# A change to a kernel

A Trainium2 kernel in Tile for eight cores. Each change is traced through the code before it is run; then its result is given, and at the end why.

## The inputs

From the reference program:

~~~python
D_MODEL = 1024
BATCH = 1
SEQ = 1024
DEPTH = 1
CHUNK = 64
MEM_LEN = 256
W_A = D_MODEL
CONV_A = 3
W_B = D_MODEL
CONV_B = 31
W_X = D_MODEL
N_HEADS_X = 4
HEAD_DIM_X = W_X // N_HEADS_X
EPS = 1e-6
SPLIT_SIZES = (
    W_A, W_A, W_A, W_A,
    W_B, W_B, W_B,
    W_X, W_X,
    D_MODEL, D_MODEL, D_MODEL,
)
IN_COLS = sum(SPLIT_SIZES)
SPLIT_POINTS = tuple(int(v) for v in np.cumsum(SPLIT_SIZES)[:-1])
kernel_name = "hybrid_shortconv_conformer_memxattn_gated"
_drawn_inputs = setup_float32
def setup_float32(seed: int = 0) -> dict:
    key = jax.random.key(0)
    ks = jax.random.split(key, 20)
    f32 = jnp.float32
    nrm = lambda k, shape: jax.random.normal(k, shape, f32)
    return {
        "x": nrm(ks[0], (BATCH, SEQ, D_MODEL)),
        "mem": nrm(ks[1], (BATCH, MEM_LEN, D_MODEL)),
        "norm_g": 1.0 + 0.02 * nrm(ks[2], (DEPTH, D_MODEL)),
        "w_in": nrm(ks[3], (DEPTH, D_MODEL, IN_COLS)) * D_MODEL ** -0.5,
        "conv_a_w": nrm(ks[4], (DEPTH, CONV_A, W_A)) * CONV_A ** -0.5,
        "w_out_a": nrm(ks[5], (DEPTH, W_A, D_MODEL)) * W_A ** -0.5,
        "conv_b_w": nrm(ks[6], (DEPTH, CONV_B, W_B)) * CONV_B ** -0.5,
        "conv_b_b": 0.02 * nrm(ks[7], (DEPTH, W_B)),
        "ln_b_g": 1.0 + 0.02 * nrm(ks[8], (DEPTH, W_B)),
        "ln_b_b": 0.02 * nrm(ks[9], (DEPTH, W_B)),
        "w_out_b": nrm(ks[10], (DEPTH, W_B, D_MODEL)) * W_B ** -0.5,
        "mem_norm_g": 1.0 + 0.02 * nrm(ks[11], (DEPTH, D_MODEL)),
        "w_kv": nrm(ks[12], (DEPTH, D_MODEL, 2 * W_X)) * D_MODEL ** -0.5,
        "w_out_x": nrm(ks[13], (DEPTH, W_X, D_MODEL)) * W_X ** -0.5,
        "w_o": nrm(ks[14], (DEPTH, D_MODEL, D_MODEL)) * D_MODEL ** -0.5,
        "final_g": 1.0 + 0.02 * nrm(ks[15], (D_MODEL,)),
    }
def setup_float32(seed=0):
    import zlib
    import numpy as np
    out = dict(_drawn_inputs(seed))
    spreads = {}
    factors = {'norm_g': 4.085,
     'conv_b_b': 63.696,
     'ln_b_g': 64.0,
     'ln_b_b': 64.0,
     'mem_norm_g': 34.741,
     'final_g': 8.187}
    for name, (base, spread) in spreads.items():
        noise = np.random.default_rng([zlib.crc32(name.encode()), seed]).standard_normal(out[name].shape)
        drawn = base * np.exp(spread * noise) if base else spread * noise
        out[name] = __import__('jax').numpy.asarray(drawn.astype(out[name].dtype))
    for name, factor in factors.items():
        out[name] = (out[name] * factor).astype(out[name].dtype)
    return out
def setup_inputs():
    return {k: jnp.asarray(v).astype(jnp.bfloat16) for k, v in setup_float32(0).items()}
~~~

## The kernel

This version passes the check below.

~~~python
import numpy as np
from contextlib import ExitStack
import concourse.bass as bass
from concourse import mybir
from concourse.libnrt import (
    PhysicalAddress,
    get_dma_mask_from_physical,
    logical_to_physical_core_id,
)
from concourse.kernels.custom_comms.mesh import (
    tile_mesh_alltoall_device,
)
BF = mybir.dt.bfloat16
FP16 = mybir.dt.float16
F32 = mybir.dt.float32
ACT = mybir.ActivationFunctionType
ALU = mybir.AluOpType
AX = mybir.AxisListType
GROUPS = [list(range(8))]
EPS = 1e-6
ALL = ("core_a", "core_b", "hbm")
C_ID, C_DL, C_PM = 0, 128, 144
C_N = 272
S_N = 8 * 41
def input_shard_spec():
    return {
        "conv_a_w": (None, None, ALL),
        "conv_b_w": (None, None, ALL),
        "conv_b_b": (None, ALL),
    }
def _consts():
    c = np.zeros((128, C_N), np.float32)
    c[:, C_ID : C_ID + 128] = np.eye(128)
    for q in range(128):
        c[q, C_DL + q % 16] = 1.0
        c[q, C_PM + q % 32 : C_PM + 128 : 32] = 1.0 / 1024
    return c
def _shifts():
    c = np.zeros((32, S_N), np.float32)
    for j in range(8):
        for tap in range(31):
            c[tap, j * 41 + 30 - tap + j] = 0.5
        c[31, j * 41 + 40] = 1.0
    return c
def kernel(tc, ins, outs):
    nc = tc.nc
    out = outs[0]
    xrow = ins["x"][0].rearrange("(t p) d -> t p d", p=8)
    w_in = ins["w_in"][0].rearrange("(kb k) n -> k kb n", k=128)
    w_kv = ins["w_kv"][0].rearrange("(kb k) n -> k kb n", k=128)
    consts = nc.inline_tensor(_consts(), name="k_consts")
    shifts = nc.inline_tensor(_shifts(), name="k_shifts")
    with ExitStack() as es:
        cp = es.enter_context(tc.sbuf_pool(name="cp", bufs=1))
        wp = es.enter_context(tc.sbuf_pool(name="wp", bufs=1))
        wk = es.enter_context(tc.sbuf_pool(name="wk", bufs=2))
        dp = es.enter_context(tc.tile_pool(name="dp", bufs=1, space=bass.MemoryType.DRAM))
        pm = es.enter_context(tc.psum_pool(name="pm", bufs=6))
        pt = es.enter_context(tc.psum_pool(name="pt", bufs=2))
        def r2(name, dt=BF, shape=(128, 1024)):
            return cp.tile(list(shape), dt, name=name, tag="r2", bufs=8)
        es.enter_context(tc.manual_schedule())
        def after(late, early):
            tc.add_manual_dep(
                late.ins,
                early.ins.name,
                mybir.DependencyInfo(mybir.DependencyClass.Sync, mybir.DependencyReason.DATA),
                reason="load order",
            )
        pid = nc.sync.partition_id()
        head = pid // 2
        half = nc.vector.partition_id() % 2
        x0 = r2("x0")
        nc.sync.dma_start(out=x0[:], in_=xrow[:, bass.ds(pid, 1), :].rearrange("t o d -> t (o d)"))
        mt = []
        for i in range(2):
            t = r2(f"mt{i}")
            nc.sync.dma_start(out=t[:], in_=ins["mem"][0, i * 128 : (i + 1) * 128, :])
            mt.append(t)
        cst = cp.tile([128, C_N], F32, name="cst")
        gs = cp.tile([16, 128], BF, name="gs")
        nc.scalar.dma_start(out=cst[:], in_=consts[:, :])
        nc.scalar.dma_start(out=gs[0:8, :], in_=ins["norm_g"][0].rearrange("(r c) -> r c", c=128))
        nc.scalar.dma_start(out=gs[8:16, :], in_=ins["mem_norm_g"][0].rearrange("(r c) -> r c", c=128))
        sht = cp.tile([32, S_N], F32, name="sht")
        small = cp.tile([64, 128], BF, name="small")
        wz = cp.tile([32, 8, 8, 128], BF, name="wz", tag="big", bufs=1)
        nc.vector.memset(small[:], 0.0)
        ones_f = cp.tile([128, 128], F32, name="ones_f")
        nc.gpsimd.memset(ones_f[:], 1.0)
        nhalf = cp.tile([128, 1], F32, name="nhalf")
        nc.gpsimd.memset(nhalf[:], -0.5)
        warm = cp.tile([128, 1], F32, name="warm")
        nc.gpsimd.tensor_tensor(warm[:], ones_f[:, 0:1], nhalf[:], ALU.pow)
        nc.gpsimd.dma_start(out=small[0:31, :], in_=ins["conv_b_w"][0])
        nc.gpsimd.dma_start(out=small[31:32, :], in_=ins["conv_b_b"][:, :])
        nc.gpsimd.dma_start(out=small[32:35, :], in_=ins["conv_a_w"][0])
        nc.gpsimd.dma_start(out=small[35:43, :], in_=ins["ln_b_g"][0].rearrange("(r c) -> r c", c=128))
        nc.gpsimd.dma_start(out=small[43:51, :], in_=ins["ln_b_b"][0].rearrange("(r c) -> r c", c=128))
        nc.gpsimd.dma_start(out=sht[:], in_=shifts[:, :])
        def load_sec(sec, name, behind=None):
            t = wp.tile([128, 8, 128], BF, name=name, tag="ws", bufs=6)
            d = nc.sync.dma_start(out=t[:], in_=w_in[:, :, bass.ds(pid * 128 + sec * 1024, 128)])
            if behind is not None:
                after(d, behind)
            return t
        def load4(src, name, behind=None):
            t = wp.tile([128, 8, 256], BF, name=name, tag="w4", bufs=12)
            d = nc.sync.dma_start(out=t[:], in_=src)
            if behind is not None:
                after(d, behind)
            return t
        wkk = load4(w_kv[:, :, bass.ds(head * 256, 256)], "wkk")
        wkv = load4(w_kv[:, :, bass.ds(head * 256 + 1024, 256)], "wkv")
        ones_bf = cp.tile([128, 128], BF, name="ones_bf")
        nc.gpsimd.memset(ones_bf[:], 1.0 / 1024.0)
        xg = cp.tile([128, 8, 132], BF, name="xg")
        nc.gpsimd.memset(xg[:, :, 0:4], 0.0)
        nc.vector.memset(wz[:, 0:4], 0.0)
        ident = cp.tile([128, 128], FP16, name="ident")
        nc.vector.tensor_copy(ident[:], cst[:, C_ID : C_ID + 128])
        identb = cp.tile([128, 128], BF, name="identb")
        nc.vector.tensor_copy(identb[:], cst[:, C_ID : C_ID + 128])
        delta = cp.tile([128, 16], BF, name="delta")
        nc.vector.tensor_copy(delta[:], cst[:, C_DL : C_DL + 16])
        def bank():
            return pm.tile([128, 512], F32, name="ps_m", tag="ps_m")
        ps_g = bank()
        nc.tensor.matmul(ps_g[:, 0:16], lhsT=gs[:, :], rhs=identb[0:16, 0:16], start=True, stop=True)
        gcol = cp.tile([128, 16], F32, name="gcol")
        nc.vector.tensor_copy(gcol[:], ps_g[:, 0:16])
        def sumsq(src):
            junk = wk.tile([128, 1024], BF, name="junk", tag="junk", bufs=2)
            ss = wk.tile([128, 1], F32, name="ss", tag="ss", bufs=4)
            nc.scalar.activation(junk[:], src[:], ACT.Square, accum_out=ss[:])
            v = wk.tile([128, 1], F32, name="rs_v", tag="rs_v", bufs=4)
            nc.vector.tensor_scalar(v[:], ss[:], 1024.0 * EPS, None, ALU.add)
            return v
        def rstd(v):
            r = wk.tile([128, 1], F32, name="rs_r", tag="rs_r", bufs=4)
            nc.gpsimd.tensor_tensor(r[:], v[:], nhalf[:], ALU.pow)
            return r
        def transposed(src, r):
            dg = wk.tile([128, 128], FP16, name="dg", tag="dg", bufs=2)
            nc.vector.tensor_scalar(dg[:], ident[:], r[:], 32.0, ALU.mult, ALU.mult)
            pss = []
            for q in range(2):
                ps = bank()
                for k in range(4):
                    kb = q * 4 + k
                    nc.tensor.matmul(
                        ps[:, k * 128 : (k + 1) * 128],
                        lhsT=src[:, kb * 128 : (kb + 1) * 128],
                        rhs=dg[:],
                        start=True,
                        stop=True,
                    )
                pss.append(ps[:].rearrange("p (k t) -> p k t", k=4))
            return pss
        def gains(c, q, n):
            return gcol[:, c + q * 4 : c + q * 4 + 4].unsqueeze(2).to_broadcast([128, 4, n])
        uT = cp.tile([128, 2, 8, 8, 64], FP16, name="uT")
        memT = cp.tile([128, 8, 256], FP16, name="memT")
        mine = cp.tile([128, 2, 8, 64], FP16, name="mine")
        def put_x(pss, hh):
            for q in range(2):
                last = nc.vector.tensor_tensor(
                    mine[:, hh, q * 4 : q * 4 + 4, :],
                    pss[q][:, :, hh * 64 : (hh + 1) * 64],
                    gains(0, q, 64),
                    ALU.mult,
                )
            return last
        def put_m(pss, i):
            for q in range(2):
                nc.vector.tensor_tensor(
                    memT[:, q * 4 : q * 4 + 4, i * 128 : (i + 1) * 128], pss[q], gains(8, q, 128), ALU.mult
                )
        flat = [uT[:, hh].rearrange("p r k t -> p r (k t)") for hh in range(2)]
        with tc.collective(replica_groups=GROUPS, shared_outs=flat, sems=2) as cc:
            rx = rstd(sumsq(x0))
            px = transposed(x0, rx)
            rm0 = rstd(sumsq(mt[0]))
            put_x(px, 0)
            pm0 = transposed(mt[0], rm0)
            sent = put_x(px, 1)
            incs = []
            for hh in range(2):
                if hh == 1:
                    rm1 = rstd(sumsq(mt[1]))
                incs.append(
                    cc.remote_dma_broadcast_einops(
                        flat[hh],
                        mine[:, hh].rearrange("p k t -> p (k t)"),
                        remote_sem=cc.sems[hh],
                        repeat="R p f -> S p R f",
                    )
                )
            for hh in range(2):
                cc.wait_inc(cc.sems[hh], incs[hh], acquire=[flat[hh]])
        wgate = load_sec(5, "wgate", sent)
        wval = load_sec(4, "wval")
        wq = load4(w_in[:, :, bass.ds(head * 256 + 7 * 1024, 256)], "wq")
        wzb = load_sec(6, "wzb")
        wzx = load4(w_in[:, :, bass.ds(head * 256 + 8 * 1024, 256)], "wzx")
        put_m(pm0, 0)
        pm1 = transposed(mt[1], rm1)
        put_m(pm1, 1)
        shift = cp.tile([32, 8, 41], BF, name="shift")
        nc.vector.tensor_copy(shift[:], sht[:].rearrange("k (j n) -> k j n", j=8))
        nc.scalar.copy(wz[:, 4:8], wz[:, 0:4])
        def urhs(kb, h):
            return uT[:, h, :, kb, :]
        def proj(w, m0, rhs, ps):
            for kb in range(8):
                nc.tensor.matmul(
                    ps, lhsT=w[:, kb, m0 : m0 + 128], rhs=rhs(kb), start=(kb == 0), stop=(kb == 7)
                )
        v3 = "p (r t) -> p r t"
        def sec(w, h):
            ps = bank()
            proj(w, 0, lambda kb: urhs(kb, h), ps[:].rearrange(v3, r=8))
            return ps
        kT = cp.tile([128, 2, 256], FP16, name="kT")
        vm = cp.tile([128, 2, 256], BF, name="vm")
        psk = bank()
        psv = bank()
        for j in range(2):
            proj(wkk, j * 128, lambda kb: memT[:, kb, :], psk[:, j * 256 : (j + 1) * 256])
        nc.vector.tensor_copy(kT[:], psk[:].rearrange("p (j m) -> p j m", j=2))
        for j in range(2):
            for kb in range(8):
                nc.tensor.matmul(
                    psv[:, j * 256 : (j + 1) * 256],
                    lhsT=memT[:, kb, j * 128 : (j + 1) * 128],
                    rhs=wkv[:, kb, :],
                    start=(kb == 0),
                    stop=(kb == 7),
                )
        nc.vector.tensor_copy(vm[:], psv[:].rearrange("p (j m) -> p j m", j=2))
        for j in range(8):
            nc.gpsimd.tensor_copy(
                wz[:, :, j, j * 16 : (j + 1) * 16], small[0:32, :].rearrange("k (g c) -> k g c", g=8)
            )
        ps_s = bank()
        nc.tensor.matmul(ps_s[:, 0:64], lhsT=small[:, :], rhs=identb[0:64, 0:64], start=True, stop=True)
        colw = cp.tile([128, 64], F32, name="colw")
        nc.vector.tensor_copy(colw[:], ps_s[:, 0:64])
        ps_v = bank()
        for g in range(8):
            for j in range(8):
                nc.tensor.matmul(
                    ps_v[:, g * 41 : (g + 1) * 41],
                    lhsT=wz[:, g, j, :],
                    rhs=shift[:, j, :],
                    start=(j == 0),
                    stop=(j == 7),
                )
        vv = cp.tile([128, 8, 41], F32, name="vv")
        nc.vector.tensor_copy(vv[:], ps_v[:, 0:328].rearrange("p (g n) -> p g n", g=8))
        tm = cp.tile([128, 8, 40, 16], BF, name="tm", tag="b10", bufs=2)
        for g in range(8):
            nc.gpsimd.tensor_tensor(
                tm[:, g],
                vv[:, g, 0:40].unsqueeze(2).to_broadcast([128, 40, 16]),
                delta[:].unsqueeze(1).to_broadcast([128, 40, 16]),
                ALU.mult,
            )
        uh = cp.tile([128, 8, 8, 64], FP16, name="uh")
        nc.vector.tensor_copy(
            uh[:].rearrange("p r k t -> p (r k t)"),
            uT[:].rearrange("p h r k t -> p (h r k t)")[:, bass.ds(half * 4096, 4096)],
        )
        yb_in = r2("yb_in", shape=(128, 8, 128))
        for h in range(2):
            psg = sec(wgate, h)
            psv = sec(wval, h)
            tg = wk.tile([128, 512], F32, name="tg", tag="tf", bufs=2)
            nc.scalar.activation(tg[:], psg[:], ACT.Tanh, scale=0.5)
            nc.vector.scalar_tensor_tensor(
                yb_in[:, :, h * 64 : (h + 1) * 64],
                tg[:].rearrange(v3, r=8),
                1.0,
                psv[:].rearrange(v3, r=8),
                ALU.add,
                ALU.mult,
            )
        scr = dp.tile([128, 1024], BF, name="scr")
        nc.sync.dma_start(out=scr[:], in_=yb_in[:].rearrange("p r t -> p (r t)"))
        for j in range(8):
            eng = nc.gpsimd if j in (1, 4, 6) else nc.sync
            eng.dma_start(
                out=xg[j * 16 : (j + 1) * 16, :, 4:132],
                in_=scr[:].rearrange("(g c) (j t) -> j c g t", g=8, j=8)[j],
            )
        wga = load_sec(9, "wga")
        wgb = load_sec(10, "wgb")
        wgx = load_sec(11, "wgx")
        wc = load_sec(1, "wc")
        qT = r2("qT", FP16, (128, 2, 512))
        for j in range(2):
            ps = bank()
            proj(wq, j * 128, lambda kb: uh[:, :, kb, :], ps[:].rearrange(v3, r=8))
            nc.scalar.activation(qT[:, j, :], ps[:], ACT.Copy, scale=1.0 / 16.0)
        sax = cp.tile([128, 8, 5, 128], BF, name="sax", tag="b10", bufs=2)
        for h in range(2):
            ps = sec(wzb, h)
            nc.scalar.activation(sax[:, :, 0, h * 64 : (h + 1) * 64], ps[:].rearrange(v3, r=8), ACT.Silu)
        mx = cp.tile([128, 4], F32, name="mx")
        sm = cp.tile([128, 4], F32, name="sm")
        rc = cp.tile([128, 4], F32, name="rc")
        pr = r2("pr", shape=[128, 4, 256])
        pT = r2("pT", shape=[128, 2, 512])
        for i2 in range(2):
            ps = bank()
            for k in range(2):
                rt = i2 * 2 + k
                for j in range(2):
                    nc.tensor.matmul(
                        ps[:, k * 256 : (k + 1) * 256],
                        lhsT=qT[:, j, rt * 128 : (rt + 1) * 128],
                        rhs=kT[:, j, :],
                        start=(j == 0),
                        stop=(j == 1),
                    )
            nc.vector.tensor_reduce(
                mx[:, i2 * 2 : i2 * 2 + 2], ps[:].rearrange("p (k m) -> p k m", k=2), AX.X, ALU.max, negate=True
            )
            for k in range(2):
                rt = i2 * 2 + k
                nc.scalar.activation(
                    pr[:, rt, :],
                    ps[:, k * 256 : (k + 1) * 256],
                    ACT.Exp,
                    bias=mx[:, rt : rt + 1],
                    accum_out=sm[:, rt : rt + 1],
                )
        nc.vector.reciprocal(rc[:], sm[:])
        for rt in range(4):
            nc.vector.tensor_scalar(pr[:, rt, :], pr[:, rt, :], rc[:, rt : rt + 1], None, ALU.mult)
        yg = r2("yg", shape=[128, 8, 128])
        for gh in range(2):
            ps = bank()
            for gi in range(4):
                g = gh * 4 + gi
                for b in range(5):
                    nc.tensor.matmul(
                        ps[:, gi * 128 : (gi + 1) * 128],
                        lhsT=tm[:, g, b * 8 : (b + 1) * 8, :],
                        rhs=xg[:, g, 4 - b : 132 - b],
                        start=(b == 0),
                        stop=(b == 4),
                    )
            convd = nc.vector.tensor_tensor(
                yg[:, gh * 4 : gh * 4 + 4, :],
                ps[:].rearrange("p (g t) -> p g t", g=4),
                vv[:, gh * 4 : gh * 4 + 4, 40:41].to_broadcast([128, 4, 128]),
                ALU.add,
            )
        wxi = load_sec(2, "wxi", convd)
        wza = load_sec(3, "wza")
        def load_outs(name, behind=None):
            v = ins[name][0].rearrange("(kb k) n -> k kb n", k=128)
            return [load4(v[:, :, c * 256 : (c + 1) * 256], f"{name}{c}", behind) for c in range(4)]
        wox = load_outs("w_out_x")
        wob = load_outs("w_out_b")
        wb = load_sec(0, "wb")
        xo = cp.tile([128, 4, 256], BF, name="xo")
        gf = cp.tile([128, 256], BF, name="gf")
        for e in range(4):
            nc.sync.dma_start(
                out=xo[e * 32 : (e + 1) * 32],
                in_=xrow[:, bass.ds(pid, 1), e * 256 : (e + 1) * 256].rearrange("(g t) o d -> t g (o d)", g=4),
            )
            nc.sync.dma_start(
                out=gf[e * 32 : (e + 1) * 32, :],
                in_=ins["final_g"][e * 256 : (e + 1) * 256].unsqueeze(0).to_broadcast([32, 256]),
            )
        rb = r2("rb", shape=[128, 8, 128])
        tile_mesh_alltoall_device(
            tc, rb[:], yg[:], "R (S c) g t -> S (g c) R t", {"c": 16}, replica_groups=GROUPS
        )
        zx = r2("zx", shape=[128, 2, 512])
        for j in range(2):
            ps = bank()
            proj(wzx, j * 128, lambda kb: uh[:, :, kb, :], ps[:].rearrange(v3, r=8))
            nc.scalar.activation(zx[:, j, :], ps[:], ACT.Silu)
        pst = pt.tile([128, 2, 512], BF, name="ps_p", tag="ps_t")
        for rt in range(4):
            for m in range(2):
                nc.tensor.transpose(
                    pst[:, m, rt * 128 : (rt + 1) * 128], pr[:, rt, m * 128 : (m + 1) * 128], identb[:]
                )
        nc.vector.tensor_copy(pT[:], pst[:])
        for j in range(2):
            ps = bank()
            for m in range(2):
                nc.tensor.matmul(
                    ps[:], lhsT=vm[:, m, j * 128 : (j + 1) * 128], rhs=pT[:, m, :], start=(m == 0), stop=(m == 1)
                )
            nc.vector.tensor_tensor(
                sax[:, :, 4, j * 64 : (j + 1) * 64],
                ps[:].rearrange(v3, r=8),
                zx[:, j, :].rearrange(v3, r=8),
                ALU.mult,
            )
        gated = []
        def gate(i, w, h):
            ps = sec(w, h)
            tg = wk.tile([128, 512], F32, name="tg", tag="tf", bufs=2)
            nc.scalar.activation(tg[:], ps[:], ACT.Tanh, scale=0.5)
            last = nc.vector.tensor_scalar(
                sax[:, :, 1 + i, h * 64 : (h + 1) * 64], tg[:].rearrange(v3, r=8), 0.5, 0.5, ALU.mult, ALU.add
            )
            gated.append(last)
        gate(0, wga, 0)
        ps_mu = bank()
        for r in range(8):
            nc.tensor.matmul(ps_mu[:, 0:128], lhsT=ones_bf[:], rhs=rb[:, r, :], start=(r == 0), stop=(r == 7))
        yc = r2("yc", shape=(128, 8, 128))
        nc.vector.tensor_tensor(
            yc[:], rb[:], ps_mu[:, 0:128].unsqueeze(1).to_broadcast([128, 8, 128]), ALU.subtract
        )
        sq = r2("sq", shape=(128, 8, 128))
        nc.scalar.activation(sq[:], yc[:], ACT.Square)
        gate(0, wga, 1)
        gate(1, wgb, 0)
        ps_va = bank()
        for r in range(8):
            nc.tensor.matmul(ps_va[:, 0:1], lhsT=sq[:, r, :], rhs=ones_bf[:, 0:1], start=(r == 0), stop=(r == 7))
        vr = cp.tile([128, 1], F32, name="vr")
        nc.vector.tensor_scalar(vr[:], ps_va[:, 0:1], EPS, None, ALU.add)
        rs = cp.tile([128, 1], F32, name="rs")
        nc.gpsimd.tensor_tensor(rs[:], vr[:], nhalf[:], ALU.pow)
        dg = cp.tile([128, 128], F32, name="dgf")
        nc.vector.tensor_scalar(dg[:], cst[:, 0:128], rs[:], None, ALU.mult)
        gate(1, wgb, 1)
        ps_r = bank()
        nc.tensor.matmul(ps_r[:, 0:128], lhsT=ones_f[:], rhs=dg[:], start=True, stop=True)
        nc.vector.tensor_tensor(yc[:], yc[:], ps_r[:, 0:128].unsqueeze(1).to_broadcast([128, 8, 128]), ALU.mult)
        gate(2, wgx, 0)
        gate(2, wgx, 1)
        woa = load_outs("w_out_a", gated[-1])
        wo = cp.tile([128, 8, 1024], BF, name="w_o", tag="big", bufs=1)
        for c in range(4):
            nc.sync.dma_start(
                out=wo[:, 2 * c : 2 * c + 2, :],
                in_=ins["w_o"][0].rearrange("(kb k) n -> k kb n", k=128)[:, 2 * c : 2 * c + 2, :],
            )
        rax = cp.tile([128, 8, 5, 128], BF, name="rax")
        tile_mesh_alltoall_device(
            tc,
            rax[:].rearrange("p r a t -> p r (a t)"),
            sax[:].rearrange("p r a t -> p r (a t)"),
            replica_groups=GROUPS,
        )
        ab = r2("ab", shape=(128, 8, 128))
        for r in range(8):
            nc.scalar.activation(
                ab[:, r, :], yc[:, r, :], ACT.Silu, bias=colw[:, 43 + r : 44 + r], scale=colw[:, 35 + r : 36 + r]
            )
        cx = cp.tile([128, 10, 128], BF, name="cx")
        za = r2("za", shape=(128, 2, 512))
        nc.vector.memset(cx[:, 0:2, 0:1], 0.0)
        for h in range(2):
            ps1 = sec(wc, h)
            ps2 = sec(wxi, h)
            ct = wk.tile([128, 512], BF, name="ct", tag="ct", bufs=2)
            nc.scalar.copy(ct[:], ps1[:])
            nc.vector.tensor_tensor(
                cx[:, 2:10, h * 64 : (h + 1) * 64],
                ct[:].rearrange(v3, r=8),
                ps2[:].rearrange(v3, r=8),
                ALU.mult,
            )
        nc.vector.tensor_copy(cx[:, 0:2, 1:128], cx[:, 8:10, 0:127])
        ca = cp.tile([128, 8, 128], F32, name="ca")
        nc.vector.tensor_scalar(ca[:], cx[:, 2:10, :], colw[:, 34:35], None, ALU.mult)
        nc.vector.scalar_tensor_tensor(ca[:], cx[:, 1:9, :], colw[:, 33:34], ca[:], ALU.mult, ALU.add)
        nc.vector.scalar_tensor_tensor(ca[:], cx[:, 0:8, :], colw[:, 32:33], ca[:], ALU.mult, ALU.add)
        for h in range(2):
            ps = sec(wza, h)
            nc.scalar.activation(za[:, h, :], ps[:], ACT.Silu)
        sa = r2("sa", shape=(128, 8, 128))
        for h in range(2):
            ps = sec(wb, h)
            hs = slice(h * 64, (h + 1) * 64)
            ba = wk.tile([128, 512], BF, name="ba", tag="ct", bufs=2)
            nc.vector.tensor_tensor(
                ba[:].rearrange(v3, r=8), ca[:, :, hs], ps[:].rearrange(v3, r=8), ALU.mult
            )
            nc.vector.tensor_tensor(
                sa[:, :, hs], ba[:].rearrange(v3, r=8), za[:, h, :].rearrange(v3, r=8), ALU.mult
            )
        ra = r2("ra", shape=(128, 8, 128))
        tile_mesh_alltoall_device(tc, ra[:], sa[:], replica_groups=GROUPS)
        nc.vector.tensor_tensor(ab[:], ab[:], rax[:, :, 0, :], ALU.mult)
        ogt = [cp.tile([128, 2, 8, 256], BF, name=f"og{i}", tag="b10", bufs=2) for i in range(2)]
        og = [ogt[g // 2][:, g % 2] for g in range(4)]
        cc = es.enter_context(
            tc.collective(replica_groups=GROUPS, shared_outs=[t[:, 1:8] for t in og], sems=4, stream="out")
        )
        ov = out[0].rearrange("(t p) d -> t p d", p=8)
        def store(eng, g, e):
            es_ = slice(e * 32, (e + 1) * 32)
            eng.dma_start(out=ov[g * 32 : (g + 1) * 32, :, e * 256 : (e + 1) * 256], in_=og[g][es_])
        def to_root(g):
            recv = cc.sems[g]
            landed = og[g][:, 1:8]
            for arm in tc.SwitchCoreId([mybir.EngineType.Pool, mybir.EngineType.SP]):
                rank = arm.logical % 8
                def phys(r):
                    return logical_to_physical_core_id(arm.logical - rank + r, arm.node_id_4, trn_type="TRN2")
                def mask(r):
                    return get_dma_mask_from_physical(phys(r), phys(0))
                if rank == 0:
                    cc.wait_entry_barrier(synchronizes=[landed])
                    cc.wait_inc(recv, sum(mask(r).bit_count() for r in range(1, 8)), acquire=[landed])
                    for e in range(2):
                        store(nc.sync, g, e)
                else:
                    pa = PhysicalAddress.from_phys(phys(0), node_id=arm.node_id_4)
                    cc.remote_dma(
                        og[g][:, rank, :],
                        og[g][:, 0, :],
                        remote_sem=recv,
                        pid=pa.pnc,
                        routing_id=pa.rid,
                        dma_engine_mask=mask(rank),
                    )
        macc = cp.tile([128, 8, 128], F32, name="macc")
        for bi, w4 in ((2, wox), (1, wob)):
            for q in range(2):
                ps = bank()
                for d in range(4):
                    db = q * 4 + d
                    for k in range(8):
                        nc.tensor.matmul(
                            ps[:, d * 128 : (d + 1) * 128],
                            lhsT=w4[db // 2][:, k, (db % 2) * 128 : (db % 2 + 1) * 128],
                            rhs=ab[:, k, :]
                            if bi == 1
                            else rax[:, k - k % 2 : k - k % 2 + 2, 4, (k % 2) * 64 : (k % 2 + 1) * 64],
                            start=(k == 0),
                            stop=(k == 7),
                        )
                dst = macc[:, q * 4 : q * 4 + 4, :]
                gsl = rax[:, q * 4 : q * 4 + 4, 1 + bi, :]
                psr = ps[:].rearrange("p (d t) -> p d t", d=4)
                if bi == 2:
                    nc.vector.tensor_tensor(dst, gsl, psr, ALU.mult)
                else:
                    tmp = wk.tile([128, 4, 128], F32, name="tmp", tag="tf", bufs=2)
                    nc.vector.tensor_tensor(tmp[:], gsl, psr, ALU.mult)
                    nc.vector.tensor_tensor(dst, dst, tmp[:], ALU.add)
        mT = r2("mT", shape=(128, 8, 128))
        psa = [bank(), bank()]
        def out_a(g, dbs):
            for db in dbs:
                for k in range(8):
                    nc.tensor.matmul(
                        psa[g][:, db * 64 : (db + 1) * 64],
                        lhsT=woa[db // 2][:, k, (db % 2) * 128 : (db % 2 + 1) * 128],
                        rhs=ra[:, k, g * 64 : (g + 1) * 64],
                        start=(k == 0),
                        stop=(k == 7),
                    )
        def merge(g):
            ts = slice(g * 64, (g + 1) * 64)
            tmp = wk.tile([128, 8, 64], F32, name="tmp", tag="tf", bufs=2)
            nc.vector.tensor_tensor(
                tmp[:], rax[:, :, 1, ts], psa[g][:].rearrange("p (d t) -> p d t", d=8), ALU.mult
            )
            nc.vector.tensor_tensor(mT[:, :, ts], macc[:, :, ts], tmp[:], ALU.add)
        pso = {}
        def out_matmul(g, ds):
            if g not in pso:
                pso[g] = bank()
            for d in ds:
                for e in range(4):
                    nc.tensor.matmul(
                        pso[g][e * 32 : (e + 1) * 32, 0:256],
                        lhsT=mT[:, d, g * 32 : (g + 1) * 32],
                        rhs=wo[:, d, e * 256 : (e + 1) * 256],
                        start=(d == 0),
                        stop=(d == 7),
                        tile_position=(0, e * 32),
                    )
        def residual(g):
            hh = wk.tile([128, 256], F32, name="hh", tag="hh", bufs=4)
            nc.vector.tensor_tensor(hh[:], xo[:, g, :], pso[g][:, 0:256], ALU.add)
            junk = wk.tile([128, 256], BF, name="junk2", tag="junk", bufs=2)
            ss = wk.tile([128, 1], F32, name="ss2", tag="ss", bufs=4)
            nc.scalar.activation(junk[:], hh[:], ACT.Square, accum_out=ss[:])
            return hh, ss
        def mean(ss):
            ps_n = bank()
            nc.tensor.matmul(ps_n[:, 0:1], lhsT=cst[:, C_PM : C_PM + 128], rhs=ss[:], start=True, stop=True)
            v = wk.tile([128, 1], F32, name="rs_v2", tag="rs_v", bufs=4)
            nc.vector.tensor_scalar(v[:], ps_n[:, 0:1], EPS, None, ALU.add)
            return rstd(v)
        def finish(g, hh, r):
            nc.vector.scalar_tensor_tensor(og[g][:, 0, :], hh[:], r[:], gf[:], ALU.mult, ALU.mult)
            to_root(g)
        out_a(0, range(8))
        merge(0)
        out_a(1, range(6))
        out_matmul(0, range(8))
        out_a(1, range(6, 8))
        h0, s0 = residual(0)
        merge(1)
        out_matmul(1, range(8))
        h1, s1 = residual(1)
        r0 = mean(s0)
        finish(0, h0, r0)
        out_matmul(2, range(8))
        r1 = mean(s1)
        h2, s2 = residual(2)
        finish(1, h1, r1)
        out_matmul(3, range(8))
        h3, s3 = residual(3)
        r2_ = mean(s2)
        finish(2, h2, r2_)
        r3 = mean(s3)
        finish(3, h3, r3)
        for arm in tc.SwitchCoreId([mybir.EngineType.Activation, mybir.EngineType.SP]):
            if arm.logical % 8 == 0:
                for g in range(4):
                    for e in range(2, 4):
                        store(nc.scalar, g, e)
~~~

## The check

Each version is built for the chip and then run in the instruction-level simulator with its race detector on. The run must end, and the outputs must be finite and agree with the reference within bounds. A version can fail by a data race, a semaphore race, a deadlock, NaN or inf, wrong values, a read of memory that it has not written, or a refusal by the build. The simulator fills memory that was never written with NaN and refuses most reads of bytes that still belong to an earlier tile. Tile gives a tile its slot at its first write; tiles of one tag take their slots in the order in which the code first writes them, while other ready work may be reordered; a deadlock over slots is found when the kernel is built.

## Change 1, to the kernel above

~~~diff
--- before.py
+++ after.py
@@ -70,7 +70,7 @@
         pid = nc.sync.partition_id()
         head = pid // 2
         half = nc.vector.partition_id() % 2
-        x0 = r2("x0")
+        x0 = cp.tile([128, 1024], BF, name="x0")
         nc.sync.dma_start(out=x0[:], in_=xrow[:, bass.ds(pid, 1), :].rearrange("t o d -> t (o d)"))
         mt = []
         for i in range(2):
@@ -159,7 +159,7 @@
             return pss
         def gains(c, q, n):
             return gcol[:, c + q * 4 : c + q * 4 + 4].unsqueeze(2).to_broadcast([128, 4, n])
-        uT = cp.tile([128, 2, 8, 8, 64], FP16, name="uT")
+        uT = cp.tile([128, 2, 8, 8, 64], FP16, name="uT", tag="uT", bufs=1)
         memT = cp.tile([128, 8, 256], FP16, name="memT")
         mine = cp.tile([128, 2, 8, 64], FP16, name="mine")
         def put_x(pss, hh):
@@ -365,13 +365,8 @@
         wox = load_outs("w_out_x")
         wob = load_outs("w_out_b")
         wb = load_sec(0, "wb")
-        xo = cp.tile([128, 4, 256], BF, name="xo")
         gf = cp.tile([128, 256], BF, name="gf")
         for e in range(4):
-            nc.sync.dma_start(
-                out=xo[e * 32 : (e + 1) * 32],
-                in_=xrow[:, bass.ds(pid, 1), e * 256 : (e + 1) * 256].rearrange("(g t) o d -> t g (o d)", g=4),
-            )
             nc.sync.dma_start(
                 out=gf[e * 32 : (e + 1) * 32, :],
                 in_=ins["final_g"][e * 256 : (e + 1) * 256].unsqueeze(0).to_broadcast([32, 256]),
@@ -495,38 +490,40 @@
         ra = r2("ra", shape=(128, 8, 128))
         tile_mesh_alltoall_device(tc, ra[:], sa[:], replica_groups=GROUPS)
         nc.vector.tensor_tensor(ab[:], ab[:], rax[:, :, 0, :], ALU.mult)
-        ogt = [cp.tile([128, 2, 8, 256], BF, name=f"og{i}", tag="b10", bufs=2) for i in range(2)]
-        og = [ogt[g // 2][:, g % 2] for g in range(4)]
+        og = cp.tile([128, 8, 1024], BF, name="og", tag="uT", bufs=1)
+        landed = [og[g * 32 : (g + 1) * 32, 1:8, :] for g in range(4)]
         cc = es.enter_context(
-            tc.collective(replica_groups=GROUPS, shared_outs=[t[:, 1:8] for t in og], sems=4, stream="out")
+            tc.collective(replica_groups=GROUPS, shared_outs=landed, sems=4, stream="out")
         )
         ov = out[0].rearrange("(t p) d -> t p d", p=8)
-        def store(eng, g, e):
-            es_ = slice(e * 32, (e + 1) * 32)
-            eng.dma_start(out=ov[g * 32 : (g + 1) * 32, :, e * 256 : (e + 1) * 256], in_=og[g][es_])
-        def to_root(g):
+        def block(g, r, e):
+            return og[g * 32 : (g + 1) * 32, r, e * 256 : (e + 1) * 256]
+        def to_root(g, src):
             recv = cc.sems[g]
-            landed = og[g][:, 1:8]
-            for arm in tc.SwitchCoreId([mybir.EngineType.Pool, mybir.EngineType.SP]):
+            for arm in tc.SwitchCoreId([mybir.EngineType.Pool]):
                 rank = arm.logical % 8
                 def phys(r):
                     return logical_to_physical_core_id(arm.logical - rank + r, arm.node_id_4, trn_type="TRN2")
                 def mask(r):
                     return get_dma_mask_from_physical(phys(r), phys(0))
                 if rank == 0:
-                    cc.wait_entry_barrier(synchronizes=[landed])
-                    cc.wait_inc(recv, sum(mask(r).bit_count() for r in range(1, 8)), acquire=[landed])
-                    for e in range(2):
-                        store(nc.sync, g, e)
+                    cc.wait_entry_barrier(synchronizes=[landed[g]])
+                    cc.wait_inc(recv, sum(mask(r).bit_count() for r in range(1, 8)), acquire=[landed[g]])
                 else:
                     pa = PhysicalAddress.from_phys(phys(0), node_id=arm.node_id_4)
-                    cc.remote_dma(
-                        og[g][:, rank, :],
-                        og[g][:, 0, :],
-                        remote_sem=recv,
-                        pid=pa.pnc,
-                        routing_id=pa.rid,
-                        dma_engine_mask=mask(rank),
+                    cc.remote_dma_fused(
+                        [
+                            bass.RemoteDMATransfer(
+                                dma_engine_mask=mask(rank),
+                                pieces=[
+                                    (
+                                        [src[e * 32 : (e + 1) * 32, :]],
+                                        [bass.Dst(block(g, rank, e), rid=pa.rid, pnc=pa.pnc, write_sem=recv.sem)],
+                                    )
+                                    for e in range(4)
+                                ],
+                            )
+                        ]
                     )
         macc = cp.tile([128, 8, 128], F32, name="macc")
         for bi, w4 in ((2, wox), (1, wob)):
@@ -573,58 +570,71 @@
             )
             nc.vector.tensor_tensor(mT[:, :, ts], macc[:, :, ts], tmp[:], ALU.add)
         pso = {}
-        def out_matmul(g, ds):
-            if g not in pso:
-                pso[g] = bank()
-            for d in ds:
+        def out_matmul(g):
+            pso[g] = bank()
+            rows = slice(g * 32, (g + 1) * 32)
+            for d in range(9):
                 for e in range(4):
+                    cols = slice(e * 256, (e + 1) * 256)
                     nc.tensor.matmul(
                         pso[g][e * 32 : (e + 1) * 32, 0:256],
-                        lhsT=mT[:, d, g * 32 : (g + 1) * 32],
-                        rhs=wo[:, d, e * 256 : (e + 1) * 256],
+                        lhsT=identb[:, rows] if d == 0 else mT[:, d - 1, rows],
+                        rhs=x0[:, cols] if d == 0 else wo[:, d - 1, cols],
                         start=(d == 0),
-                        stop=(d == 7),
+                        stop=(d == 8),
                         tile_position=(0, e * 32),
                     )
-        def residual(g):
-            hh = wk.tile([128, 256], F32, name="hh", tag="hh", bufs=4)
-            nc.vector.tensor_tensor(hh[:], xo[:, g, :], pso[g][:, 0:256], ALU.add)
+        def sumsq_out(g):
             junk = wk.tile([128, 256], BF, name="junk2", tag="junk", bufs=2)
             ss = wk.tile([128, 1], F32, name="ss2", tag="ss", bufs=4)
-            nc.scalar.activation(junk[:], hh[:], ACT.Square, accum_out=ss[:])
-            return hh, ss
+            nc.scalar.activation(junk[:], pso[g][:, 0:256], ACT.Square, accum_out=ss[:])
+            return ss
         def mean(ss):
             ps_n = bank()
             nc.tensor.matmul(ps_n[:, 0:1], lhsT=cst[:, C_PM : C_PM + 128], rhs=ss[:], start=True, stop=True)
             v = wk.tile([128, 1], F32, name="rs_v2", tag="rs_v", bufs=4)
             nc.vector.tensor_scalar(v[:], ps_n[:, 0:1], EPS, None, ALU.add)
             return rstd(v)
-        def finish(g, hh, r):
-            nc.vector.scalar_tensor_tensor(og[g][:, 0, :], hh[:], r[:], gf[:], ALU.mult, ALU.mult)
-            to_root(g)
+        def finish(g, r):
+            of = wk.tile([128, 256], BF, name="of", tag="of", bufs=4)
+            nc.vector.scalar_tensor_tensor(of[:], pso[g][:, 0:256], r[:], gf[:], ALU.mult, ALU.mult)
+            return of
+        def own(g, of, eng):
+            for e in range(4):
+                eng(block(g, 0, e), of[e * 32 : (e + 1) * 32, :])
         out_a(0, range(8))
         merge(0)
         out_a(1, range(6))
-        out_matmul(0, range(8))
+        out_matmul(0)
         out_a(1, range(6, 8))
-        h0, s0 = residual(0)
+        s0 = sumsq_out(0)
         merge(1)
-        out_matmul(1, range(8))
-        h1, s1 = residual(1)
+        out_matmul(1)
+        s1 = sumsq_out(1)
         r0 = mean(s0)
-        finish(0, h0, r0)
-        out_matmul(2, range(8))
+        of0 = finish(0, r0)
+        own(0, of0, nc.vector.tensor_copy)
+        to_root(0, of0)
+        out_matmul(2)
+        s2 = sumsq_out(2)
         r1 = mean(s1)
-        h2, s2 = residual(2)
-        finish(1, h1, r1)
-        out_matmul(3, range(8))
-        h3, s3 = residual(3)
+        of1 = finish(1, r1)
+        to_root(1, of1)
+        out_matmul(3)
+        s3 = sumsq_out(3)
+        own(1, of1, nc.scalar.copy)
         r2_ = mean(s2)
-        finish(2, h2, r2_)
+        of2 = finish(2, r2_)
+        to_root(2, of2)
+        own(2, of2, nc.scalar.copy)
         r3 = mean(s3)
-        finish(3, h3, r3)
-        for arm in tc.SwitchCoreId([mybir.EngineType.Activation, mybir.EngineType.SP]):
+        of3 = finish(3, r3)
+        own(3, of3, nc.vector.tensor_copy)
+        to_root(3, of3)
+        for arm in tc.SwitchCoreId([mybir.EngineType.SP]):
             if arm.logical % 8 == 0:
                 for g in range(4):
-                    for e in range(2, 4):
-                        store(nc.scalar, g, e)
+                    nc.sync.dma_start(
+                        out=ov[g * 32 : (g + 1) * 32].rearrange("t p d -> t (p d)"),
+                        in_=og[g * 32 : (g + 1) * 32].rearrange("t p d -> t (p d)"),
+                    )
~~~

### Trace

1. The diff, hunk by hunk.
- `x0` leaves the `r2` tag (8 slots) for its own tile of 2,048 B per partition.
- `uT` gets `tag="uT", bufs=1`.
- `xo` and its four loads go; `gf` stays.
- `og` becomes one `[128, 8, 1024]` tile in the `uT` slot. `landed` is four 32-partition slices at ranks 1 to 7.
- `to_root` runs on Pool only and sends four pieces per rank by `remote_dma_fused`, still on `cc.sems[g]`.
- `out_matmul` gains a ninth accumulation step, with `identb` and `x0`.
- `residual` becomes `sumsq_out`, which reads PSUM. `finish` reads PSUM into `of`, and `own` copies the local block.
- The tail is one SP store per group.

2. Space. `uT` is 2·8·8·64·2 = 16,384 B and `og` is 8·1024·2 = 16,384 B, so the shared slot does not grow. `x0` adds 2,048 B and `xo` frees 2,048 B. `hh` frees 4·1,024 B and `of` adds 4·512 B. The total does not grow; `b10` still needs 10,240 B for `tm` and `sax`.

3. `r2` slots without `x0`. First writes come as mt0, mt1, yb_in, qT, pr, yg, rb, zx: eight tiles. The next, `pT`, needs mt0, last read by `transposed(mt[0], rm0)`, long past. `yc` takes mt1, `sq` takes yb_in (read by the `scr` store), `ab` takes qT (read by the scores). Later tiles likewise follow dead ones. No tile here waits on a later one.

4. Does `x0` survive to its new read? It is written by the first SP load and has no sharer in its tag. The last read is in `out_matmul`, and nothing rewrites it. The slot question ends there.

5. The residual in numbers. For d = 0 the output at partitions e*32 is sum over k of `identb[k, g*32+m] * x0[k, e*256+n]`, that is `x0[g*32+m, e*256+n]`. The removed `xo[e*32+t, g]` held the row `xrow[g*32+t, pid]` at the same columns, so the value is the same. For d = 1 the operands are `mT[:, 0]` and `wo[:, 0]`; for d = 8, `mT[:, 7]` and `wo[:, 7]`. All are bf16. `start` is on d = 0 and `stop` on d = 8.

6. Do four `start` matmuls in one bank clear each other? The outputs begin at 0, 32, 64 and 96, with M = 32. The Trainium skill's PSUM page says that the first matmul clears bits over the bank in only the quadrants it writes. Each e owns one quadrant, so the four groups are independent.

7. Banks now live longer, because `finish` reads `pso[g]`. First writes after the branch sums: psa0, psa1, pso0, pso1, n0, pso2 fill six slots. n1 can have psa0 (free after `merge(0)`), pso3 can have psa1 (after `merge(1)`), n2 can have pso0 (after `finish(0)`) and n3 can have pso1 (after `finish(1)`). Each release precedes its taker in code, and `mean(s0)` needs none of the later banks. No cycle.

8. Same-bank readers. ACT reads `pso[g]` in `sumsq_out`, and DVE reads it in `finish`. Could the two meet? `finish` needs `r`, which comes through `mean(ss)` from that ACT instruction's `accum_out`. The data chain orders them. PE writes go to other banks at that time.

9. Operands. `scalar_tensor_tensor` has one PSUM tensor, a [128,1] fp32 scalar and SBUF `gf`, within the one-PSUM-input limit. `own` copies 32 partitions from e*32 to g*32, all quadrant starts, with one input on DVE or ACT. `of` has 4 slots and 4 tiles, so no reuse.

10. The slot change `uT` to `og`. The last reads of `uT` are in `sec(wb, h)`, before the ra exchange. `og` is first touched at the collective that names `landed`, so its slot waits for those PE reads. Can a peer write too early on the root? The send belongs to a collective with `shared_outs=landed`, and the root arm has `wait_entry_barrier(synchronizes=[landed[g]])`. The former `og` tiles also took over an older slot (`b10`) under this collective. The body that makes the sender wait is not printed.

11. Layout. `block(g, rank, e)` is partitions g*32 to g*32+31, row `rank`, columns e*256 on; its source is `of[e*32:...]`. Since `xrow` puts token t*8+p at (t, p), core `rank` owns p = rank, and `ov[g*32+t, p, d]` equals `og[g*32+t, p, d]`. The final store's `t (p d)` is contiguous on both sides, with 8,192 elements per row. `own` fills rank 0 for all g, and ranks 1 to 7 arrive from peers, so every byte stored is written.

12. The semaphore count. The root waits for the sum of `mask(r).bit_count()`. Formerly one `remote_dma` gave one increment per engine in the mask. Now one transfer has one mask but four pieces, each naming `write_sem=recv.sem`. If each piece posted, the count would fill fourfold and the store could run early. If each engine posts once per transfer, the count is exact. The Trainium skill's DMA page says that each participating engine's last descriptor posts the increment for a DMA, which fits the unchanged constant, but the fused call's body is not printed. This stays open.

13. Pool order. On the root, `to_root(0)` blocks Pool before the `pow` for r1. Peers' group 0 sends need the root's entry signal, issued earlier, and none of the root's r1. So the wait ends. Peers never wait for the root's results.

14. Tail. SP reads `og` after Pool's `wait_inc(..., acquire=[landed[g]])` and after the `own` copies; Tile has those as writes to the same tile. Earlier the Activation stores relied on the same hand-over between arms. On other ranks nothing reads the unfilled rows.

15. Weighing. Space, slots, banks, the residual matmul and the layout agree. The riskiest new access is the root's store of `og[g*32:...]` after the four-piece send; `cc.wait_inc(recv, ...)` closes it if the engines post once per transfer, as the mask-based count implies. No printed line shows a fault, so a pass is expected, with a data race or semaphore race on that count as the remaining doubt.

Verdict before the run: it passes the check (chance of passing: 72 in 100).

### Result

The version passed the check.

## Why change 1 passed

A near version read memory that it had not written, or went out of bounds:

~~~text
concourse.bass_interp.WorkerFailure: Worker process crashed during simulation: 1 (exit code 1)
Worker 1 raised RuntimeError: Attempt to read data for sbuf tensor og_861 (id: 111) accessed memory that's potentially conflicting with
- uT_163 (line 162, id: 25)
~~~

From that version to this one:

~~~diff
--- before.py
+++ after.py
@@ -501,5 +501,5 @@
         def to_root(g, src):
             recv = cc.sems[g]
-            for arm in tc.SwitchCoreId([mybir.EngineType.Pool, mybir.EngineType.SP]):
+            for arm in tc.SwitchCoreId([mybir.EngineType.Pool]):
                 rank = arm.logical % 8
                 def phys(r):
@@ -510,8 +510,4 @@
                     cc.wait_entry_barrier(synchronizes=[landed[g]])
                     cc.wait_inc(recv, sum(mask(r).bit_count() for r in range(1, 8)), acquire=[landed[g]])
-                    nc.sync.dma_start(
-                        out=ov[g * 32 : (g + 1) * 32].rearrange("t p d -> t (p d)"),
-                        in_=og[g * 32 : (g + 1) * 32].rearrange("t p d -> t (p d)"),
-                    )
                 else:
                     pa = PhysicalAddress.from_phys(phys(0), node_id=arm.node_id_4)
@@ -636,2 +632,9 @@
         own(3, of3, nc.vector.tensor_copy)
         to_root(3, of3)
+        for arm in tc.SwitchCoreId([mybir.EngineType.SP]):
+            if arm.logical % 8 == 0:
+                for g in range(4):
+                    nc.sync.dma_start(
+                        out=ov[g * 32 : (g + 1) * 32].rearrange("t p d -> t (p d)"),
+                        in_=og[g * 32 : (g + 1) * 32].rearrange("t p d -> t (p d)"),
+                    )
~~~

The place where it could most easily have broken is the root's store, which reads all eight ranks' rows of `og`. `landed` covers only rows `1:8`, so `cc.wait_inc(recv, ..., acquire=[landed[g]])` makes later reads of those rows wait for the peers' data. It does nothing for row 0, which only `own` writes.

`own(1, ...)` stands after `to_root(1, of1)`, and `own(2, ...)` after `to_root(2, of2)`; groups 0 and 3 have `own` first. The near version stored inside `to_root`, so its stores of groups 1 and 2 came in program order before the write of their row 0. Those bytes lie in the slot shared with `uT`, and the message reports a read of `og_861` that conflicts with `uT_163`. It names neither the group nor the row, and does not explain why worker 1 raised it; group 1 is the likely first.

This version puts the four stores after `own(3, of3, nc.vector.tensor_copy)` and `to_root(3, of3)`. Every `own` then precedes every store in code, and Tile orders the reads behind those writes. The rule that a read of bytes still belonging to an earlier tile is refused comes from the check and the message; the coverage of `landed` comes from the code.

On a chip. No chip run of this version is shown, and a pass in the simulator leaves that open.

The trace in hindsight. The forecast was right. Steps 11 and 14 decided it: "`own` fills rank 0 for all g", and the store comes "after the `own` copies".

Step 13 is false where it means the wait for the peers' sends by "`to_root(0)` blocks Pool before the `pow` for r1". `cc.wait_inc` as written executes nothing and holds no engine; this core's later accesses to `landed[g]` wait. Step 14 makes the same mistake in "Pool's `wait_inc`": the SP store waits for the count because it reads `landed[g]` after the arms join, not because Pool has passed a wait.

Step 15 credits `cc.wait_inc(recv, ...)` with closing the store. It covers ranks 1 to 7, while row 0 rests on the `own` order.

Steps 10 and 12 rested on bodies not printed, the sender's wait and the fused count. The pass settles both doubts for the simulator only.

To carry over. When a store of a whole gathered tile moves relative to local copies into it, check that each row is written before the store in code order: an `acquire=` list protects only the slices it names.
